# Pool engine's set-up of the block-diagonal work tiles before the RWKV pair loop

A Trainium2 kernel in raw Bass, reviewed for correctness before it was run.

## The reference

~~~python
import jax, jax.numpy as jnp
from jax import lax
import numpy as np
D_MODEL = 1024
BATCH = 1
SEQ = 512
DEPTH = 2
CHUNK = 64
N_MEM = 256
HEAD_DIM = 64
N_HEADS = D_MODEL // HEAD_DIM
DECAY_LORA = 64
AAA_LORA = 64
GATE_LORA = 128
GN_EPS = 64e-5
N_MIX = 6
SB_BLOCK = 128
X_HEADS = 4
X_HEAD_DIM = D_MODEL // X_HEADS
N_GROUPS = 4
EXPERTS_PER_GROUP = 8
TOP_K = 2
D_EXPERT = 256
NORM_EPS = 1e-6
N_RWKV = (DEPTH + 1) // 2
N_SB = DEPTH // 2
kernel_name = "rwkv7_stickbreak_memx_hmoe_trunk"
def _rms_norm(x, g):
    xf = x.astype(jnp.float32)
    y = xf * lax.rsqrt(jnp.mean(xf * xf, axis=-1, keepdims=True) + NORM_EPS)
    return (y * g.astype(jnp.float32)).astype(x.dtype)
def _rwkv7_time_mix(h, mix, wr, wk, wv, w0, w1, w2, a0, a1, a2, g1, g2,
                    k_k, k_a, r_k, lnx_w, lnx_b, wo):
    B, S, C = h.shape
    H, N = N_HEADS, HEAD_DIM
    f32 = jnp.float32
    dt = h.dtype
    h_prev = jnp.pad(h, ((0, 0), (1, 0), (0, 0)))[:, :-1]
    dx = h_prev - h
    xr, xw, xk, xv, xa, xg = [h + dx * mix[i] for i in range(N_MIX)]
    r = (xr @ wr).astype(f32)
    k = (xk @ wk).astype(f32)
    v = (xv @ wv).astype(f32)
    w_log = -jax.nn.softplus(-(w0 + jnp.tanh(xw @ w1) @ w2).astype(f32)) - 0.5
    decay = jnp.exp(-jnp.exp(w_log))
    a = jax.nn.sigmoid((a0 + (xa @ a1) @ a2).astype(f32))
    g = jax.nn.sigmoid(xg @ g1) @ g2
    kk = (k * k_k).reshape(B, S, H, N)
    kk = kk / jnp.maximum(jnp.linalg.norm(kk, axis=-1, keepdims=True), 1e-12)
    k = k * (1.0 + (a - 1.0) * k_a)
    rh = r.reshape(B, S, H, N)
    kh = k.reshape(B, S, H, N)
    vh = v.reshape(B, S, H, N)
    bh = kk * a.reshape(B, S, H, N)
    dh = decay.reshape(B, S, H, N)
    def to_chunks(t):
        return jnp.moveaxis(t, 1, 0).reshape(S // CHUNK, CHUNK, B, H, N)
    def frame_step(state, inp):
        r_t, d_t, k_t, v_t, kk_t, b_t = inp
        sa = jnp.einsum('bhvk,bhk->bhv', state, -kk_t)
        state = (state * d_t[:, :, None, :]
                 + sa[..., None] * b_t[:, :, None, :]
                 + v_t[..., None] * k_t[:, :, None, :])
        y_t = jnp.einsum('bhvk,bhk->bhv', state, r_t)
        return state, y_t
    def chunk_step(state, inp_chunk):
        return lax.scan(frame_step, state, inp_chunk)
    state0 = jnp.zeros((B, H, N, N), f32)
    _, y = lax.scan(chunk_step, state0,
                    (to_chunks(rh), to_chunks(dh), to_chunks(kh), to_chunks(vh),
                     to_chunks(kk), to_chunks(bh)))
    y = jnp.moveaxis(y.reshape(S, B, H, N), 0, 1)
    mu = jnp.mean(y, axis=-1, keepdims=True)
    var = jnp.mean(jnp.square(y - mu), axis=-1, keepdims=True)
    y = ((y - mu) * lax.rsqrt(var + GN_EPS)).reshape(B, S, C) * lnx_w + lnx_b
    bonus = jnp.sum(rh * kh * r_k, axis=-1, keepdims=True) * vh
    y = y + bonus.reshape(B, S, C)
    return (y * g).astype(dt) @ wo
def _stick_breaking_attention(h, wqkv, wo):
    B, S, C = h.shape
    H, N = N_HEADS, HEAD_DIM
    f32 = jnp.float32
    qkv = (h @ wqkv).reshape(B, S, 3, H, N).astype(f32)
    q = qkv[:, :, 0] * (N ** -0.5)
    k = qkv[:, :, 1]
    v = qkv[:, :, 2]
    outs = []
    for blk in range(S // SB_BLOCK):
        q0 = blk * SB_BLOCK
        end = q0 + SB_BLOCK
        z = jnp.einsum('bthd,bshd->bhts', q[:, q0:end], k[:, :end])
        t_idx = q0 + jnp.arange(SB_BLOCK)[:, None]
        s_idx = jnp.arange(end)[None, :]
        before = s_idx < t_idx
        log_fail = jnp.where(before, jax.nn.log_sigmoid(-z), 0.0)
        later = lax.cumsum(log_fail, axis=3, reverse=True) - log_fail
        att = jnp.where(before, jnp.exp(jax.nn.log_sigmoid(z) + later), 0.0)
        outs.append(jnp.einsum('bhts,bshd->bthd', att, v[:, :end]))
    o = jnp.concatenate(outs, axis=1).reshape(B, S, C)
    return o.astype(h.dtype) @ wo
def _memory_cross_attention(h, mem_k, mem_v, wq, wo):
    B, S, C = h.shape
    q = (h @ wq).reshape(B, S, X_HEADS, X_HEAD_DIM)
    scores = jnp.einsum('bthd,bmhd->bhtm', q, mem_k).astype(jnp.float32) * (X_HEAD_DIM ** -0.5)
    p = jax.nn.softmax(scores, axis=-1).astype(h.dtype)
    o = jnp.einsum('bhtm,bmhd->bthd', p, mem_v).reshape(B, S, C)
    return o @ wo
def _hierarchical_moe(h, wg, bg, we, be, w1, w3, w2):
    B, S, C = h.shape
    G, E = N_GROUPS, EXPERTS_PER_GROUP
    f32 = jnp.float32
    t = h.reshape(B * S, C)
    g_logits = (t @ wg).astype(f32) + bg
    g_prob = jax.nn.softmax(g_logits, axis=-1)
    group = jnp.argmax(g_logits, axis=-1)
    p_group = jnp.take_along_axis(g_prob, group[:, None], axis=-1)
    e_logits = ((t @ we).astype(f32) + be).reshape(-1, G, E)
    e_sel = jnp.take_along_axis(e_logits, group[:, None, None], axis=1)[:, 0]
    top_val, top_idx = lax.top_k(e_sel, TOP_K)
    top_w = jax.nn.softmax(top_val, axis=-1) * p_group
    gate_e = jnp.sum(jax.nn.one_hot(top_idx, E, dtype=f32) * top_w[..., None], axis=1)
    gate = jax.nn.one_hot(group, G, dtype=f32)[:, :, None] * gate_e[:, None, :]
    y = jnp.zeros((B * S, C), f32)
    for gi in range(G):
        hid = jax.nn.silu(jnp.einsum('td,edf->tef', t, w1[gi])) * jnp.einsum('td,edf->tef', t, w3[gi])
        hid = hid * gate[:, gi, :, None].astype(hid.dtype)
        y = y + jnp.einsum('tef,efd->td', hid, w2[gi]).astype(f32)
    return y.astype(h.dtype).reshape(B, S, C)
def setup_inputs(seed: int = 0) -> dict:
    key = jax.random.key(seed)
    ks = iter(jax.random.split(key, 48))
    f32 = jnp.float32
    C, H, N = D_MODEL, N_HEADS, HEAD_DIM
    G, E, F = N_GROUPS, EXPERTS_PER_GROUP, D_EXPERT
    def nrm(shape, scale):
        return jax.random.normal(next(ks), shape, f32) * scale
    def gain(shape):
        return 1.0 + nrm(shape, 0.02)
    return {
        "x": nrm((BATCH, SEQ, C), 1.0),
        "mem": nrm((BATCH, N_MEM, C), 1.0),
        "norm_mix": gain((DEPTH, C)),
        "norm_cross": gain((DEPTH, C)),
        "norm_ffn": gain((DEPTH, C)),
        "norm_mem": gain((C,)),
        "norm_final": gain((C,)),
        "rw_mix": jax.random.uniform(next(ks), (N_RWKV, N_MIX, C), f32),
        "rw_wr": nrm((N_RWKV, C, C), C ** -0.5),
        "rw_wk": nrm((N_RWKV, C, C), C ** -0.5),
        "rw_wv": nrm((N_RWKV, C, C), C ** -0.5),
        "rw_w0": jax.random.uniform(next(ks), (N_RWKV, C), f32, -2.5, 1.0),
        "rw_w1": nrm((N_RWKV, C, DECAY_LORA), C ** -0.5),
        "rw_w2": nrm((N_RWKV, DECAY_LORA, C), 0.5 * DECAY_LORA ** -0.5),
        "rw_a0": nrm((N_RWKV, C), 0.5),
        "rw_a1": nrm((N_RWKV, C, AAA_LORA), C ** -0.5),
        "rw_a2": nrm((N_RWKV, AAA_LORA, C), 0.5 * AAA_LORA ** -0.5),
        "rw_g1": nrm((N_RWKV, C, GATE_LORA), C ** -0.5),
        "rw_g2": nrm((N_RWKV, GATE_LORA, C), GATE_LORA ** -0.5),
        "rw_kk": 1.0 + nrm((N_RWKV, C), 0.1),
        "rw_ka": 1.0 + nrm((N_RWKV, C), 0.1),
        "rw_rk": nrm((N_RWKV, H, N), 0.1),
        "rw_lnx_w": gain((N_RWKV, C)),
        "rw_lnx_b": nrm((N_RWKV, C), 0.02),
        "rw_wo": nrm((N_RWKV, C, C), C ** -0.5),
        "sb_wqkv": nrm((N_SB, C, 3 * C), C ** -0.5),
        "sb_wo": nrm((N_SB, C, C), C ** -0.5),
        "xa_wq": nrm((DEPTH, C, C), C ** -0.5),
        "xa_wkv": nrm((C, 2 * C), C ** -0.5),
        "xa_wo": nrm((DEPTH, C, C), C ** -0.5),
        "moe_wg": nrm((DEPTH, C, G), C ** -0.5),
        "moe_bg": nrm((DEPTH, G), 0.01),
        "moe_we": nrm((DEPTH, C, G * E), C ** -0.5),
        "moe_be": nrm((DEPTH, G * E), 0.01),
        "moe_w1": nrm((DEPTH, G, E, C, F), C ** -0.5),
        "moe_w3": nrm((DEPTH, G, E, C, F), C ** -0.5),
        "moe_w2": nrm((DEPTH, G, E, F, C), F ** -0.5),
    }
def reference(x, mem, norm_mix, norm_cross, norm_ffn, norm_mem, norm_final,
              rw_mix, rw_wr, rw_wk, rw_wv, rw_w0, rw_w1, rw_w2, rw_a0, rw_a1, rw_a2,
              rw_g1, rw_g2, rw_kk, rw_ka, rw_rk, rw_lnx_w, rw_lnx_b, rw_wo,
              sb_wqkv, sb_wo, xa_wq, xa_wkv, xa_wo,
              moe_wg, moe_bg, moe_we, moe_be, moe_w1, moe_w3, moe_w2):
    B = mem.shape[0]
    mem_kv = (_rms_norm(mem, norm_mem) @ xa_wkv).reshape(B, N_MEM, 2, X_HEADS, X_HEAD_DIM)
    mem_k = mem_kv[:, :, 0]
    mem_v = mem_kv[:, :, 1]
    h = x
    for i in range(DEPTH):
        hn = _rms_norm(h, norm_mix[i])
        j = i // 2
        if i % 2 == 0:
            h = h + _rwkv7_time_mix(hn, rw_mix[j], rw_wr[j], rw_wk[j], rw_wv[j],
                                    rw_w0[j], rw_w1[j], rw_w2[j], rw_a0[j], rw_a1[j], rw_a2[j],
                                    rw_g1[j], rw_g2[j], rw_kk[j], rw_ka[j], rw_rk[j],
                                    rw_lnx_w[j], rw_lnx_b[j], rw_wo[j])
        else:
            h = h + _stick_breaking_attention(hn, sb_wqkv[j], sb_wo[j])
        h = h + _memory_cross_attention(_rms_norm(h, norm_cross[i]), mem_k, mem_v,
                                        xa_wq[i], xa_wo[i])
        h = h + _hierarchical_moe(_rms_norm(h, norm_ffn[i]), moe_wg[i], moe_bg[i],
                                  moe_we[i], moe_be[i], moe_w1[i], moe_w3[i], moe_w2[i])
    return _rms_norm(h, norm_final)
_drawn_inputs = setup_inputs
def setup_inputs(seed=0):
    import zlib
    import numpy as np
    out = dict(_drawn_inputs(seed))
    spreads = {}
    factors = {'norm_cross': 5.488, 'norm_final': 7.486, 'moe_bg': 3.335, 'moe_be': 4.36}
    for name, (base, spread) in spreads.items():
        noise = np.random.default_rng([zlib.crc32(name.encode()), seed]).standard_normal(out[name].shape)
        drawn = base * np.exp(spread * noise) if base else spread * noise
        out[name] = __import__('jax').numpy.asarray(drawn.astype(out[name].dtype))
    for name, factor in factors.items():
        out[name] = (out[name] * factor).astype(out[name].dtype)
    return out
~~~

## The kernel before

This version passed the check below.

Parts that the change does not touch are left out, as marked.

~~~python
from contextlib import ExitStack
import concourse.bass as bass
from concourse import mybir
F32 = mybir.dt.float32
I32 = mybir.dt.int32
ALU = mybir.AluOpType
ACT = mybir.ActivationFunctionType
AX = mybir.AxisListType
P = 128
C = 1024
T = 512
NT = T // P
KC = C // P
NPAIR = KC
HD = 64
CH = 64
NCH = T // CH
M = 256
XH = 4
XD = C // XH
G, E = 4, 8
NE = G * E
F = 256
BLK = 64
NOVER = (2 * T - NE) // BLK
NBLK = NE + NOVER
EPS = 1e-6
GN_EPS = 64e-5
DECAY_C = float(2.718281828459045 ** -0.5)
XSCALE = float(XD) ** -0.5
BIG = 1e30
NO_ROW = 1024
RING = 3
PLAN = [
# ... lines 35 to 43 left out
NBANK = 4
SEVEN = ["wr", "wk", "wv", "rwo", "xq0", "xo0", "sq", "sk", "sv", "so", "xq1", "xo1"]
SEVEN_T = ["wr", "wk", "wv", "xq0", "sq", "sk", "xq1"]
SEVEN_BANKS = [0, 1, 2, 3, 0, 1, 0, 1, 0, 2, 3, 1, 2, 3]
TILE_DONE = [8, 10, 11, 13]
SUMS_BEFORE = {_name: 8 * _j - (4 if _j > SEVEN.index("sk") else 0) for _j, _name in enumerate(SEVEN)}
FIRST, OWNER, BANK_OF, PREVIOUS = {}, [], [], []
# ... lines 51 to 63 left out
UNITS = ["wr", "wr", "wk", "wk", "wv", "wv",
# ... lines 65 to 67 left out
STEPS = [("XRa", "B"), ("RbXT", "B"), ("A", "F"), ("C", "F"), ("X2T", "B"), ("R2", "B"), ("RW", "F"), ("VaT", "F"),
         ("R3", "B"), ("Q2", "F"), ("QZ", "F"), ("WV", "F"), ("RPG", "B"), ("H", "B"), ("Q4TZ2", "F"), ("Q4", "F"),
         ("BK", "F"), ("YL", "B"), ("Q8", "F"), ("Z3", "F"), ("Z4", "F")]
STEP_NO = {}
# ... lines 72 to 76 left out
ACT_OUTS = [("xra", "B"), ("xt", "B"), ("rb", "B"), ("r2", "B"), ("v", "F"), ("at", "F"), ("r3", "B"), ("q2", "F"),
            ("q2t", "F"), ("wv", "F"), ("h0", "B"), ("h1", "B"), ("q4tz2", "F"), ("bk", "F"), ("z3", "F"), ("z4", "F"),
            ("y", "B")]
VEC_OUTS = [("rbt", "F"), ("mdt", "F"), ("md", "F"), ("nf", "F"), ("x2ti", "B"), ("rw", "F"), ("zo", "F"), ("rpp", "B"),
            ("gt0", "B"), ("gt1", "B"), ("q4", "F"), ("q8i", "F")]
ACT_NO, VEC_NO = {}, {}
# ... lines 83 to 90 left out
def trunk(nc, A, out, scratch):
    ctx = ExitStack()
    with ctx:
        def sb(name, shape, dt=F32):
            return ctx.enter_context(nc.sbuf_tensor(name, shape, dt))
        sems = {}
        def S(name):
            if name not in sems:
                sems[name] = ctx.enter_context(nc.semaphore(name))
# ... lines 100 to 102 left out
        PS = ctx.enter_context(nc.psum_tensor("PS", [P, 8, 512], F32))
# ... lines 104 to 120 left out
        ARENA = 34 * 1024
# ... lines 122 to 135 left out
        K_ = at(0, [KC, T])
        R_ = at(4, [KC, T])
        V_ = at(8, [KC, T])
# ... lines 139 to 142 left out
        KK = at(12, [KC, T])
        SG = at(16, [KC, T])
        AS = at(20, [KC, T])
# ... lines 146 to 161 left out
        PC = sb("PC", [P, 2, NCH])
        gn_eps = sb("gn_eps", [P, 1])
        hW = h[:, :, :].rearrange("p t c -> p (t c)")
        S_ = hW[:, 0:512]
# ... lines 166 to 175 left out
        NM = 2 * NT
        BT = [at(28 + 0.5 * m, [T]) for m in range(2)]
        KT = [at(29 + 0.5 * m, [T]) for m in range(2)]
        GT = at(30, [NCH, P])
        Hs = at(31, [NCH, P])
        dPC = at(33.5, [NCH, HD])
        MI = at(24, [NM, P])
        NR = at(25, [NM, P])
# ... lines 184 to 187 left out
        RW = [unit(2 * m, NM, P) for m in range(2)]
        Vt = [unit(4 + m, NM, HD) for m in range(2)]
        RBK = [unit(6 + 3 * m, NM, 3 * HD) for m in range(2)]
        Q2 = unit(12, NM, HD)
        Z3 = Q2
        QZ = unit(13, NM, P)
# ... lines 194 to 196 left out
        XR = unit(19, NM, 3 * HD)
        R3 = unit(19, NM, P)
        XT = unit(22, NM, HD)
        X2TI = unit(23, NM, HD)
        Rpp = ringW[:, 512 * 23:512 * 24]
        YT = at(0, [KC, T])
# ... lines 203 to 270 left out
        SMALL = 16 * (7 + 1 + 7 + 6)
# ... lines 272 to 321 left out
        NORMS = [("mix0", NT), ("mem", M // P), ("cross0", NT), ("ffn0", NT), ("mix1", NT), ("cross1", NT),
                 ("ffn1", NT), ("final", NT)]
        WHOLE = [(n, c) for n, c in NORMS if n[:3] != "ffn"]
        NIDX = {n: j for j, (n, _) in enumerate(WHOLE)}
        TILE0 = {n: sum(c for _, c in WHOLE[:j]) for j, (n, _) in enumerate(WHOLE)}
        TPOSE0 = {"mix0": 0, "mem": KC}
        LATE = ["cross0", "ffn0", "mix1", "cross1", "ffn1"]
# ... lines 329 to 334 left out
        GAIN = {"mix0": 0, "cross0": 1, "ffn0": 2, "mix1": 3, "cross1": 4, "ffn1": 5, "mem": 6}
# ... lines 336 to 661 left out
        MIXES = [("w1", 1), ("a1", 4), ("g1", 5), ("wr", 0), ("wk", 2), ("wv", 3)]
        LORA_AT = {"w1": (0, 64), "a1": (64, 64), "g1": (128, 128)}
# ... lines 664 to 679 left out
            left_sums(vec, "wr", RK_S1)
            sums_T(vec, "wr", xm[1], RK_S1, RK_TS["wr"], R_)
            mix(4, *MIXES[4])
            last_sum(vec, "wr", xm[1], RK_TS["wr"])
            last_adds(vec, "wr", R_)
            left_sums(vec, "wk", RK_S1)
            sums_T(vec, "wk", xm[0], RK_S1, RK_TS["wk"], K_)
            mix(5, *MIXES[5])
            last_sum(vec, "wk", xm[0], RK_TS["wk"])
            last_adds(vec, "wk", K_)
        RK_S1 = at(8, [4, 512])
        WV_S1, WV_TS = at(28, [4, 512]), in_place(xm[1], at(30, [4, M]))
        RK_TS = {"wr": in_place(xm[1], at(10, [4, M])), "wk": in_place(xm[0], at(10, [4, M]))}
        def rwkv_proj_pe(pe):
            pe.wait_ge(S("small_in"), SMALL)
            pe.transpose(PS[:, 5, 0:7 * KC], prow[:, :], ident[0:7 * KC, 0:7 * KC]).then_inc(S("prm_turned"), 1)
            for n, (name, _) in enumerate(MIXES):
                def ready(e, k, n=n):
                    e.wait_ge(S("mixed"), KC * n + k + 1)
                x_ = xm[n % 2]
                g = FIRST[name]
                if name in LORA_AT:
                    o, m = LORA_AT[name]
                    bank_free(pe, g)
                    for k in range(KC):
                        ready(pe, k)
                        ins = pe.matmul(PS[HD:P, BANK_OF[g], :] if name == "a1" else PS[0:m, BANK_OF[g], :],
                                        l1[:, k, o:o + m], x_[:, k, :],
                                        start=(k == 0), stop=(k == KC - 1))
                    ins.then_inc(S("proj_filled"), 1)
                elif name == "wv":
                    rates_pe(pe)
                    seven_T_pe(pe, name, x_, WV_S1, WV_TS, ready, {(3, 1): lambda: norms_pe(pe)})
                else:
                    seven_T_pe(pe, name, x_, RK_S1, RK_TS[name], ready, {})
        def rwkv_proj_act(act):
            act.activation(twa[0:HD, :], group_out(act, FIRST["w1"])[0:HD, :], ACT.Tanh).then_inc(S("proj_out_A"), 1)
            act.activation(twa[HD:P, :], group_out(act, FIRST["a1"])[HD:P, :], ACT.Copy).then_inc(S("proj_out_A"), 1)
            act.activation(sg1[:, :], group_out(act, FIRST["g1"]), ACT.Sigmoid).then_inc(S("proj_out_A"), 1)
            T_out(act, "wr", R_)
            T_out(act, "wk", K_)
            rates_act(act)
            T_out(act, "wv", V_, range(2))
            act.wait_ge(S("pre_norm"), KC)
            act.activation(KK[:, :, :], KK[:, :, :], ACT.Sqrt).then_inc(S("kk_root"), 1)
            k2_step(act, 0)
            exponentials(act, 0)
            exponentials_of_gaps(act, 0)
            T_out(act, "wv", V_, range(2, 8))
        def prm_vec(vec):
            vec.wait_ge(S("prm_turned"), 1)
            vec.tensor_copy(prm[:, :, :], PS[:, 5, 0:7 * KC].rearrange("p (n j) -> p n j", n=7)).then_inc(S("prm_ready"), 1)
            vec.wait_ge(S("prm_ready"), 1)
            vec.tensor_scalar(one_ka[:, :], prm[:, 3, :], -1.0, 1.0, ALU.mult, ALU.add).then_inc(S("prm_ready"), 1)
        def rates_pe(pe):
            group_evacuated(pe, FIRST["a1"])
            for j in range(KC):
                if j >= 2:
                    pe.wait_ge(S("pre_sig"), 2 * j - 2)
                else:
                    xT_there(pe, "mix0", 6 + j)
                    pe.wait_ge(S("prm_ready"), 1)
                pe.matmul(PS[:, 4 + 2 * (j % 2), :], w2s[half(0), P * j:P * j + P], twa[half(0), :], start=True, stop=True)
                pe.matmul(PS[:, 5 + 2 * (j % 2), :], a2s[half(1), P * j:P * j + P], twa[half(1), :], start=True, stop=True)\
                    .then_inc(S("pre_filled"), 1)
        def norms_pe(pe):
            pe.wait_ge(S("pre_sig"), 2 * KC)
            for j in range(KC):
                pe.wait_ge(S("pre_sq"), j + 1)
                if j >= 4:
                    pe.wait_ge(S("pre_norm"), j - 3)
                pe.matmul(PS[:, 4 + j % 4, :], hones[:, :], KK[:, j, :], start=True, stop=True)\
                    .then_inc(S("pre_summed"), 1)
        def rates_act(act):
            act.wait_ge(S("prm_ready"), 2)
            act.wait_ge(S("mixed"), KC * len(MIXES))
            for j in range(KC):
                act.wait_ge(S("pre_filled"), j + 1)
                act.activation(SG[:, j, :], PS[:, 4 + 2 * (j % 2), :], ACT.Sigmoid, bias=prm[:, 0, j:j + 1])\
                    .then_inc(S("pre_sig"), 1)
                act.activation(AS[:, j, :], PS[:, 5 + 2 * (j % 2), :], ACT.Sigmoid, bias=prm[:, 1, j:j + 1])\
                    .then_inc(S("pre_sig"), 1)
            for j in range(KC):
                chunks_out(act, "wk", j // 2)
                act.activation(KK[:, j, :], K_[:, j, :], ACT.Square, scale=prm[:, 2, j:j + 1]).then_inc(S("pre_sq"), 1)
        def rwkv_pre_vec(vec):
            vec.memset(notfirst, 1.0).then_inc(S("notfirst_ready"), 1)
            vec.wait_ge(S("notfirst_ready"), 1)
            vec.memset(split(notfirst, [NCH, CH])[:, :, 0:1], 0.0).then_inc(S("notfirst_ready"), 1)
            vec.wait_ge(S("notfirst_ready"), 2)
            left_sums(vec, "wv", WV_S1)
            vec.wait_ge(S("pre_sig"), 2 * KC)
            sums(vec, 0)
            sums_T(vec, "wv", xm[1], WV_S1, WV_TS, V_)
            for j in range(KC):
                vec.wait_ge(S("pre_summed"), j + 1)
                vec.tensor_scalar(KK[:, j, :], PS[:, 4 + j % 4, :], 1e-24, None, ALU.max).then_inc(S("pre_norm"), 1)
            vec.wait_ge(S("kk_root"), 1)
            for j in range(KC):
                vec.reciprocal(KK[:, j, :], KK[:, j, :]).then_inc(S("kk_recip"), 1)
                vec.wait_ge(S("kk_recip"), j + 1)
                vec.scalar_tensor_tensor(out=KK[:, j, :], in0=K_[:, j, :], scalar=prm[:, 2, j:j + 1],
                                         in1=KK[:, j, :], op0=ALU.mult, op1=ALU.mult).then_inc(S("kk_ready"), 1)
            last_sum(vec, "wv", xm[1], WV_TS)
            last_adds(vec, "wv", V_)
        def half(hh):
            return slice(HD * hh, HD * hh + HD)
        def filled(eng, step, j):
            eng.wait_ge(S("rows0_filled"), STEP_NO[step, j] + 1)
            eng.wait_ge(S("rows1_filled"), STEP_NO[step, j] + 1)
        def moved(eng, name, j):
            eng.wait_ge(S("pair_act_out" if (name, j) in ACT_NO else "pair_vec_out"),
                        ACT_NO[name, j] if (name, j) in ACT_NO else VEC_NO[name, j])
        def two_banks(b, lo, n, w):
            return PS[:, 2 * b:2 * b + 2, lo:lo + n * w].rearrange("p k (t d) -> p k t d", t=n)
        def eight(m):
            return m.rearrange("p (k t) d -> p k t d", k=2)
        def spread(m, w):
            return m.unsqueeze(1).unsqueeze(1).to_broadcast([P, 2, NT, w])
        def sums(vec, p):
            if p:
                vec.wait_ge(S("pi_ready"), p)
                vec.wait_ge(S("pc_ready"), p)
                vec.wait_ge(S("gap_before"), p)
                vec.wait_ge(S("gap_after"), p)
                vec.wait_ge(S("b2k2_ready"), 2 * p)
            vec.tensor_tensor_scan(S_, notfirst, SG[:, p, :], 0.0, ALU.mult, ALU.add).then_inc(S("sum_ready"), 1)
            vec.wait_ge(S("sum_ready"), p + 1)
            s3 = split(S_, [NCH, CH])
            vec.tensor_tensor(split(Pe, [NCH, CH]), s3, s3[:, :, CH - 1:CH].to_broadcast([P, NCH, CH]),
                              ALU.subtract).then_inc(S("gap_after"), 1)
        def factor_b(vec, p):
            vec.wait_ge(S("k2_ready"), p + 1)
            vec.wait_ge(S("pi_ready"), p + 1)
            vec.tensor_tensor(KT[p % 2], k2, Pi, ALU.mult).then_inc(S("factors"), 1)
            vec.wait_ge(S("b_ready"), p + 1)
            vec.tensor_tensor(BT[p % 2], bb, Pi, ALU.mult).then_inc(S("factors"), 1)
        def factor_rk(vec, p):
            vec.wait_ge(S("gap_before"), p + 1)
            vec.scalar_tensor_tensor(out=SG[:, p, :], in0=R_[:, p, :], scalar=prm[:, 4, p:p + 1], in1=k2,
                                     op0=ALU.mult, op1=ALU.mult).then_inc(S("factors"), 1)
        def factor_a(vec, p):
            vec.wait_ge(S("pp_ready"), p + 1)
            vec.wait_ge(S("b_ready"), p + 1)
            vec.scalar_tensor_tensor(out=KK[:, p, :], in0=KK[:, p, :], scalar=-1.0, in1=Pp,
                                     op0=ALU.mult, op1=ALU.mult).then_inc(S("factors"), 1)
        def factor_r(vec, p):
            vec.wait_ge(S("pf_ready"), p + 1)
            vec.wait_ge(S("factors"), 5 * p + 3)
            vec.tensor_tensor(R_[:, p, :], R_[:, p, :], Pf, ALU.mult).then_inc(S("factors"), 1)
        def k2_step(act, p):
            if p:
                act.wait_ge(S("factors"), 5 * p)
                act.wait_ge(S("b2k2_ready"), 2 * p)
            act.activation(k2, AS[:, p, :], ACT.Identity, bias=one_ka[:, p:p + 1], scale=prm[:, 3, p:p + 1])\
                .then_inc(S("k2_step"), 1)
        def exponentials(act, p):
            act.wait_ge(S("sum_ready"), p + 1)
            if p:
                act.wait_ge(S("factors"), 5 * p)
            act.activation(Pi, S_, ACT.Exp, scale=DECAY_C).then_inc(S("pi_ready"), 1)
            act.activation(Pf, S_, ACT.Exp, scale=-DECAY_C).then_inc(S("pf_ready"), 1)
            if p >= 2:
                act.wait_ge(S("dpc_ready"), p - 1)
            act.activation(PC[:, p % 2, :], split(S_, [NCH, CH])[:, :, CH - 1], ACT.Exp, scale=-DECAY_C)\
                .then_inc(S("pc_ready"), 1)
        def exponentials_of_gaps(act, p):
            act.wait_ge(S("gap_before"), p + 1)
            act.activation(Pp, Pp, ACT.Exp, scale=-DECAY_C).then_inc(S("pp_ready"), 1)
            act.wait_ge(S("gap_after"), p + 1)
            act.activation(Pe, Pe, ACT.Exp, scale=DECAY_C).then_inc(S("pe_ready"), 1)
        def pair_pool(pool):
            def gaps_and_keys(p):
                pool.wait_ge(S("sum_ready"), p + 1)
                if p:
                    pool.wait_ge(S("factors"), 5 * p)
                pool.tensor_tensor(Pp, S_, SG[:, p, :], ALU.subtract).then_inc(S("gap_before"), 1)
                pool.wait_ge(S("k2_step"), p + 1)
                pool.tensor_tensor(k2, k2, K_[:, p, :], ALU.mult).then_inc(S("k2_ready"), 1)
                pool.wait_ge(S("kk_ready"), p + 1)
                pool.wait_ge(S("b2k2_ready"), 2 * p)
                pool.tensor_tensor(bb, KK[:, p, :], AS[:, p, :], ALU.mult).then_inc(S("b_ready"), 1)
            def decays(j):
                pool.wait_ge(S("pc_ready"), j + 1)
                if j:
                    moved(pool, "gt1", j - 1)
                pool.tensor_tensor(dPC, ident2[:, :].unsqueeze(1).to_broadcast([P, NCH, HD]),
                                   PC[:, j % 2, :].unsqueeze(2).to_broadcast([P, NCH, HD]), ALU.mult)\
                    .then_inc(S("dpc_ready"), 1)
            def state_keys(p):
                pool.wait_ge(S("pe_ready"), p + 1)
                pool.wait_ge(S("b_ready"), p + 1)
                pool.wait_ge(S("k2_ready"), p + 1)
                pool.tensor_tensor(AS[:, p, :], bb, Pe, ALU.mult).then_inc(S("b2k2_ready"), 1)
                pool.tensor_tensor(K_[:, p, :], k2, Pe, ALU.mult).then_inc(S("b2k2_ready"), 1)
            gaps_and_keys(0)
            decays(0)
            state_keys(0)
            pool.wait_ge(S("proj_filled"), FIRST["wv"] + 14)
            pool.memset(GT, 0.0).then_inc(S("zeros_ready"), 1)
            pool.memset(Hs, 0.0).then_inc(S("zeros_ready"), 1)
            pool.tensor_copy(MI[:, :, HD:P], ident2[:, :].unsqueeze(1).to_broadcast([P, NM, HD]))\
                .then_inc(S("zeros_ready"), 1)
            for it in range(-1, NPAIR):
                p = it + 2
                if p < NPAIR:
                    gaps_and_keys(p)
                if 0 <= it < NPAIR - 1:
                    decays(it + 1)
                if p < NPAIR:
                    state_keys(p)
        def pair_act(act):
            def out(dst, src):
                act.activation(dst, src, ACT.Copy).then_inc(S("pair_act_out"), 1)
            for it in range(-1, NPAIR):
                W = banks_of(it)
                j, f, p = it, it + 1, it + 2
                if j >= 0:
                    filled(act, "XRa", j)
                    out(eight(XR[:, :, 0:P]), two_banks(W[0], 0, NT, P))
                    filled(act, "RbXT", j)
                    out(eight(XT), two_banks(W[1], NT * HD, NT, HD))
                    out(eight(XR[:, :, P:3 * HD]), two_banks(W[1], 0, NT, HD))
                    filled(act, "R2", j)
                    out(eight(R2), two_banks(W[1], 0, NT, P))
                if f < NPAIR:
                    filled(act, "VaT", f)
                    out(eight(Vt[f % 2]), two_banks(W[3], 0, NT, HD))
                    out(eight(NR[:, :, HD:P]), two_banks(W[3], NT * HD, NT, HD))
                if p < NPAIR:
                    k2_step(act, p)
                if j >= 0:
                    filled(act, "R3", j)
                    out(eight(R3), two_banks(W[0], 0, NT, P))
                if f < NPAIR:
                    filled(act, "Q2", f)
                    out(eight(Q2), two_banks(W[1], 0, NT, HD))
                    filled(act, "QZ", f)
                    moved(act, "zo", f)
                    out(eight(QZ[:, :, 0:HD]), two_banks(W[2], 0, NT, P)[:, :, :, 0:HD])
                    filled(act, "WV", f)
                    out(eight(WVt), two_banks(W[3], 0, NT, HD))
                if j >= 0:
                    filled(act, "H", j)
                    if j == 0:
                        act.wait_ge(S("zeros_ready"), 3)
                    for a in range(2):
                        out(Hs.rearrange("p (t q) d -> p q t d", q=2)[half(a), :, :, half(a)],
                            two_banks(W[1], 0, NT, HD)[half(a)])
                if f < NPAIR:
                    filled(act, "Q4TZ2", f)
                    out(eight(Q4TZ2), two_banks(W[2], 0, NT, P))
                if p < NPAIR:
                    exponentials(act, p)
                if f < NPAIR:
                    filled(act, "BK", f)
                    out(eight(RBK[f % 2][:, :, HD:3 * HD]), two_banks(W[3], 0, NT, P))
                    filled(act, "Z3", f)
                    out(eight(Z3), two_banks(W[3], 0, NT, HD))
                if p < NPAIR:
                    exponentials_of_gaps(act, p)
                if f < NPAIR:
                    filled(act, "Z4", f)
                    out(eight(Z4), two_banks(W[2], 0, NT, HD))
                if j >= 0:
                    act.wait_ge(S("y_filled"), j + 1)
                    out(K_[:, j, :].rearrange("p (t q d) -> p q t d", q=2, d=HD), two_banks(W[0], 0, NT, HD))
        def pair_vec(vec):
            factor_b(vec, 0)
            factor_rk(vec, 0)
            factor_a(vec, 0)
            factor_r(vec, 0)
            eye = spread(ident2[:, :], HD)
            for it in range(-1, NPAIR):
                W = banks_of(it)
                j, f, p = it, it + 1, it + 2
                if f < NPAIR:
                    filled(vec, "A", f)
                    products = two_banks(W[2], 0, NT, P)
                    vec.tensor_tensor(eight(RBK[f % 2][:, :, 0:HD]), products[:, :, :, 0:HD], spread(mU64i, HD), ALU.mult)\
                        .then_inc(S("pair_vec_out"), 1)
                    vec.tensor_tensor(eight(MI[:, :, 0:HD]), products[:, :, :, HD:P], spread(mU16s, HD),
                                      ALU.mult).then_inc(S("pair_vec_out"), 1)
                    filled(vec, "C", f)
                    vec.tensor_tensor(eight(Md), two_banks(W[3], 0, NT, HD), spread(mL16s, HD), ALU.mult)\
                        .then_inc(S("pair_vec_out"), 1)
                    vec.tensor_tensor(eight(NR[:, :, 0:HD]), two_banks(W[3], 0, NT, HD), spread(mLoff, HD), ALU.mult)\
                        .then_inc(S("pair_vec_out"), 1)
                if j >= 0:
                    filled(vec, "X2T", j)
                    vec.tensor_tensor(eight(X2TI), two_banks(W[0], 0, NT, HD), eye, ALU.add)\
                        .then_inc(S("pair_vec_out"), 1)
                if f < NPAIR:
                    filled(vec, "RW", f)
                    vec.tensor_tensor(eight(RW[f % 2]), two_banks(W[2], 0, NT, P), spread(mRW, P), ALU.mult)\
                        .then_inc(S("pair_vec_out"), 1)
                if p < NPAIR:
                    sums(vec, p)
                if f < NPAIR:
                    filled(vec, "QZ", f)
                    vec.tensor_tensor(eight(QZ[:, :, HD:P]), two_banks(W[2], 0, NT, P)[:, :, :, HD:P], eye, ALU.add)\
                        .then_inc(S("pair_vec_out"), 1)
                if j >= 0:
                    filled(vec, "RPG", j)
                    read, decayed = [two_banks(W[0], 0, NT, P)[:, :, :, HD * m:HD * m + HD] for m in range(2)]
                    vec.tensor_tensor(Rpp.rearrange("p (t q d) -> p q t d", q=2, d=HD), read,
                                      R_[:, j, :].rearrange("p (t q d) -> p q t d", q=2, d=HD), ALU.add)\
                        .then_inc(S("pair_vec_out"), 1)
                    vec.wait_ge(S("dpc_ready"), j + 1)
                    if j == 0:
                        vec.wait_ge(S("zeros_ready"), 3)
                    for a in range(2):
                        vec.tensor_tensor(GT.rearrange("p (t q) d -> p q t d", q=2)[half(a), :, :, half(a)],
                                          decayed[half(a)],
                                          dPC.rearrange("p (t q) d -> p q t d", q=2)[half(a)], ALU.add)\
                            .then_inc(S("pair_vec_out"), 1)
                if f < NPAIR:
                    filled(vec, "Q4", f)
                    vec.tensor_copy(eight(Q4), two_banks(W[3], 0, NT, HD)).then_inc(S("pair_vec_out"), 1)
                def state(c):
                    if j >= 0:
                        moved(vec, "h1", j)
                        vec.wait_ge(S("state_filled"), (NCH - 2) * j + c)
                        vec.tensor_tensor(Hs[:, c, :], PS[:, 2 * W[1] + 1, P * (c % 2):P * (c % 2) + P], Hs[:, c, :], ALU.add)\
                            .then_inc(S("state_out"), 1)
                state(1)
                if p < NPAIR:
                    factor_b(vec, p)
                state(2)
                if p < NPAIR:
                    factor_rk(vec, p)
                state(3)
                if f < NPAIR:
                    filled(vec, "Q8", f)
                    vec.tensor_tensor(eight(Q8I), two_banks(W[2], 0, NT, HD), eye, ALU.add).then_inc(S("pair_vec_out"), 1)
                state(4)
                if f < NPAIR:
                    vec.wait_ge(S("bonus_filled"), f + 1)
                    vec.tensor_tensor(V_[:, f, :], V_[:, f, :], PS[:, 2 * W[1], :], ALU.mult).then_inc(S("bonus_out"), 1)
                state(5)
                if p < NPAIR:
                    factor_a(vec, p)
                state(6)
                if p < NPAIR:
                    factor_r(vec, p)
        def pair_pe(pe):
            ra = arena[:, 0:4 * 8192].rearrange("p (x y) -> p x y", y=8192)
            def quads(emit):
                for t in range(NT):
                    for r, c in ((0, 0), (1, 1), (0, 1), (1, 0)):
                        ins = emit(t, r, c)
                        if t == NT - 1 and r != c:
                            ins.then_inc(S(f"rows{r}_filled"), 1)
            def mm(out, lhs, rhs, start=True):
                return pe.matmul(out, lhs, rhs, start=start, stop=True, skip_group_check=True)
            def chunk(t, q):
                return slice(P * t + CH * q, P * t + CH * q + CH)
            def eye(r):
                return ident2[half(r), :]
            def at_chunk(m, r, n, lo=0, hi=HD):
                return m[half(r), n, lo:hi]
            group_evacuated(pe, FIRST["wv"] + 11)
            group_evacuated(pe, FIRST["wv"] + 13)
            pe.wait_ge(S("pre_norm"), KC)
            pe.wait_ge(S("zeros_ready"), 3)
            for it in range(-1, NPAIR):
                W = banks_of(it)
                j, f = it, it + 1
                closing, opening = j >= 0, f < NPAIR
                def spot(w, t, r, c, width, lo=0):
                    return PS[half(c), 2 * W[w] + r, lo + width * t:lo + width * t + width]
                def own(w, m, lo, hi, at_lo, width):
                    step = width if at_lo == 0 else P
                    for r, c in ((0, 0), (1, 1), (0, 1), (1, 0)):
                        d = PS[half(c), 2 * W[w] + r, 0:NT * step].rearrange("p (t d) -> p t d", t=NT)
                        mm(d[:, :, at_lo:at_lo + hi - lo], eye(r), m[half(r), NT * c:NT * c + NT, lo:hi])
                def turn_tile(w, r, lo, tile):
                    return pe.transpose(PS[:, 2 * W[w] + r, lo:lo + HD], tile, eye(r))
                if closing:
                    moved(pe, "z4", j)
                    quads(lambda t, r, c: mm(spot(0, t, r, c, P), at_chunk(Z4, r, NT * c + t),
                                             at_chunk(NR, r, NT * (r ^ c) + t, 0, P)))
                    pe.wait_ge(S("bonus_out"), j + 1)
                    def rb_xt(t, r, c):
                        mm(spot(1, t, r, c, HD), at_chunk(Z4, r, NT * c + t), at_chunk(WVt, r, NT * c + t))
                        return mm(spot(1, t, r, c, HD, NT * HD), at_chunk(NR, r, NT * (r ^ c) + t),
                                  at_chunk(Z4, r, NT * c + t))
                    quads(rb_xt)
                def rk_chunk(r, t, c):
                    lo = 4096 + 512 * f + P * t + CH * c
                    return ra[half(r), 0:2, lo:lo + CH]
                if opening:
                    pe.wait_ge(S("factors"), 5 * f + 5)
                    def first_products(t, r, c):
                        both = spot(2, t, r, c, P)
                        if r == 0:
                            return mm(both, BT[f % 2][half(r), chunk(t, c)], rk_chunk(r, t, c))
                        mm(both[:, 0:HD], BT[f % 2][half(r), chunk(t, c)], R_[half(r), f, chunk(t, c)])
                        return mm(both[:, HD:P], BT[f % 2][half(r), chunk(t, r ^ c)], KK[half(r), f, chunk(t, r ^ c)])
                    quads(first_products)
                    if j >= 1:
# ... lines 1081 to 1141 left out
                def state(c):
                    if closing:
# ... lines 1144 to 1146 left out
                        else:
                            pe.wait_ge(S("state_out"), (NCH - 2) * j + c - 1)
                        pe.matmul(PS[:, 2 * W[1] + 1, P * (c % 2):P * (c % 2) + P], GT[:, c, :], Hs[:, c - 1, :],
                                  start=True, stop=True).then_inc(S("state_filled"), 1)
                state(1)
# ... lines 1152 to 1188 left out
                if closing:
                    filled(pe, "YL", j)
                    for c in range(1, NCH):
                        if c == NCH - 1:
                            pe.wait_ge(S("state_out"), (NCH - 2) * j + c - 1)
                        ins = pe.matmul(PS[:, 2 * W[0] + c % 2, HD * (c // 2):HD * (c // 2) + HD], Hs[:, c - 1, :],
                                        Rpp[:, CH * c:CH * c + CH], start=False, stop=(c == NCH - 1),
                                        skip_group_check=True)
                    ins.then_inc(S("y_filled"), 1)
        GPRE = FIRST["gate"]
# ... lines 1199 to 1254 left out
        RWO_SUMS = at(4, [4, 512]), at(6, [4, 2 * P])
# ... lines 1256 to 1340 left out
        XO_SUMS = at(20, [4, 512]), at(15, [4, 2 * P])
# ... lines 1342 to 1411 left out
        NDEEP = 3
# ... lines 1413 to 1420 left out
        NU = NPAIR * NT
        SQ_S1, SQ_TS = at(24, [4, 512]), [at(m, [4, M]) for m in range(4)]
        SV_SUMS = at(24, [4, 512]), at(26, [4, 2 * P])
# ... lines 1424 to 1582 left out
        SO_SUMS = at(4, [4, 512]), at(6, [4, 2 * P])
# ... lines 1584 to 1587 left out
        NPE = NE // 2
# ... lines 1589 to 1612 left out
        OB = at(32.9375, [NT, 2, NPE])
        OS = at(22.75, [NT, 2, P])
# ... lines 1615 to 1642 left out
        NCOL = NPE + NOVER
# ... lines 1644 to 1651 left out
        NSTEP = 76
# ... lines 1653 to 1763 left out
        def moe_choice_vec(vec, l):
# ... lines 1765 to 1775 left out
            def group_and_first(t):
# ... lines 1777 to 1786 left out
                O = O12[:, 0, t, :]
                first_equal(O, mel, v1[:, c], s1[:, c], w32[:, :])
                do(vec.tensor_scalar(O, O, s1[:, c], None, ALU.is_equal))
            def second(t):
                c = slice(t, t + 1)
                O = O12[:, 1, t, :]
# ... lines 1793 to 2413 left out
_INS = ["x", "mem", "norm_mix", "norm_cross", "norm_ffn", "norm_mem", "norm_final",
# ... lines 2415 to 2418 left out
def kernel(**inputs):
# ... lines 2420 to 2424 left out
    for name in _INS:
        a = _np.ascontiguousarray(inputs[name])
        arrays[f"in_{name}"] = a
        aps[name] = nc.dram_tensor(f"in_{name}", a.shape, mybir.dt.from_np(a.dtype), kind="ExternalInput").ap()
    out = nc.dram_tensor("out_0", (1, T, C), F32, kind="ExternalOutput").ap()
    scratch = {
        "rows": nc.dram_tensor("normed_rows", (T, C), F32, kind="Internal").ap(),
        "blocks": nc.dram_tensor("expert_rows", (NBLK * BLK, C), F32, kind="Internal").ap(),
# ... lines 2433 to 2437 left out
~~~

## The change

Before the loop over head pairs, the Pool engine prepares the constant parts of the tiles that the loop fills: zeros in the state-transition tile and an identity in the right half of `MI`. The edit shortens this preparation by dropping the zero fill of `Hs`, since the Scalar engine writes the `H` results into `Hs` for every pair and the Vector engine updates it chunk by chunk. Pool reaches its own loop one instruction sooner, with the rest of the schedule unchanged.

~~~diff
--- before.py
+++ after.py
@@ -876,9 +876,8 @@
             decays(0)
             state_keys(0)
             pool.wait_ge(S("proj_filled"), FIRST["wv"] + 14)
             pool.memset(GT, 0.0).then_inc(S("zeros_ready"), 1)
-            pool.memset(Hs, 0.0).then_inc(S("zeros_ready"), 1)
             pool.tensor_copy(MI[:, :, HD:P], ident2[:, :].unsqueeze(1).to_broadcast([P, NM, HD]))\
                 .then_inc(S("zeros_ready"), 1)
             for it in range(-1, NPAIR):
                 p = it + 2
~~~

## The check

The check is the build for the chip, then a run in the instruction-level simulator with its race detector on. The run must end, and the outputs must be finite and agree with the reference within bounds. The ways it can end:

A. it passes
B. a data race: two accesses to the same memory (SBUF, PSUM or DRAM) that nothing orders, a PSUM bank conflict among them
C. a semaphore race: a wait that different increments can meet, or an increment or clear that is not ordered with a wait and can change what the wait sees
D. deadlock or hang: instructions wait on each other for ever, whether the build finds the cycle, the simulator stops, or the run times out
E. NaN or inf turns up in an output or on the way
F. wrong values: finite, but they differ from the reference by more than the check allows
G. a read of memory that was never written or still holds another tile's data, or an access out of bounds
H. the build refuses the kernel: no space, an operand or instruction that the hardware rules do not allow, or a check of the builder such as low-precision accumulation
I. the chip stops the program with an error

## The review, before the run

**Semaphore `zeros_ready`: the riskiest item.** Before the edit, `pair_pool` raised it three times, once each for `pool.memset(GT, 0.0)`, `pool.memset(Hs, 0.0)` and the `pool.tensor_copy(MI[:, :, HD:P], ...)`. These stand outside the `for it in range(-1, NPAIR)` loop, so each runs once. After the edit two increments of 1 remain, and the final value is 2.

The visible waits are unchanged:
- `pair_pe`, before its loop: `pe.wait_ge(S("zeros_ready"), 3)`.
- `pair_act`, at `j == 0` before the `H` evacuation: `act.wait_ge(S("zeros_ready"), 3)`.
- `pair_vec`, at `j == 0` before the `GT` writes: `vec.wait_ge(S("zeros_ready"), 3)`.

All three ask for 3. The old total was exactly 3, which fits there being no other producer. `S(name)` returns one semaphore per name, so a further increment would have to stand in an omitted part. That would have made the old total 4. That is unlikely.

**Trace.** PE passes `group_evacuated(pe, FIRST["wv"] + 11)`, the one for `+ 13`, and `pre_norm >= 8`; the eight `pre_norm` increments in `rwkv_pre_vec` still occur. PE then stands at `zeros_ready >= 3` with the value 2. It issues no matmul of trip `it = -1`.

- Vector runs `factor_b(vec, 0)` to `factor_r(vec, 0)`, then stops at `filled(vec, "A", 0)`, because `rows0_filled` and `rows1_filled` come from PE's `quads`.
- Scalar stops at `filled(act, "VaT", 0)` on the same pair of semaphores.
- Pool enters its loop at `it = -1` and waits in `gaps_and_keys(1)` for `sum_ready >= 2`. That needs `sums(vec, 1)`, which Vector never reaches.

No engine left can raise `zeros_ready`, so the program cannot end. The waits in Scalar and Vector at `j == 0` would block in the same way, but PE blocks first.

**Contents of `Hs`.** Scalar writes only `[half(a), :, :, half(a)]`, the two diagonal 64 by 64 blocks of each chunk. The state matmul takes the whole `Hs[:, c - 1, :]` as moving operand, the state add covers all of `Hs[:, c, :]`, and the last product uses all of `Hs[:, c - 1, :]` as stationary operand.

The off-diagonal blocks therefore need the zeros that were removed. Without them, old arena contents would mix the two heads of a pair. `at(31, [NCH, P])` is arena space, so this could be stale finite data or unwritten bytes. Lowering the waits to 2 would expose this second fault. The run does not get that far.

**Checked and safe.**
- `GT` is still zeroed and `MI`'s identity half still written, both after `proj_filled >= FIRST["wv"] + 14`.
- `dpc_ready`, `k2_ready`, `b_ready` and `b2k2_ready` are untouched by the edit, and their counts for p = 0 still hold.
- No new access is added, so no new race or PSUM bank conflict arises before the stall. The Vector factors for p = 0 are ordered as before.
- Shapes, dtypes and operand rules are unchanged, so the instructions give the build nothing new to refuse.

**Least trusted place:** `pe.wait_ge(S("zeros_ready"), 3)` in `pair_pe`, against two remaining increments.

Chances: A 1%, B 1%, C 1%, D 93%, E 1%, F 2%, G 1%, H 0%, I 0%.

Forecast: D

## The result

The version deadlocked.

~~~text
DeadlockException: Deadlock detected!
simulate(): machine quiescent with 5 timeline(s) still parked — deadlock:
  core 0 I-11737: parked on SemWait { wait: SyncWait { sync_type: semaphore, id: 187, ant_name: Some("rows0_filled"), wait_mode: sem_ge_imm, wait_value: Some(1), wait_reg: None }, receive_overhead_ns: 11 }
  core 0 I-1394: parked on SemWait { wait: SyncWait { sync_type: semaphore, id: 187, ant_name: Some("rows0_filled"), wait_mode: sem_ge_imm, wait_value: Some(4), wait_reg: None }, receive_overhead_ns: 4 }
  core 0 I-3599: parked on SemWait { wait: SyncWait { sync_type: semaphore, id: 149, ant_name: Some("zeros_ready"), wait_mode: sem_ge_imm, wait_value: Some(3), wait_reg: None }, receive_overhead_ns: 12 }
  core 0 I-653: parked on SemWait { wait: SyncWait { sync_type: semaphore, id: 139, ant_name: Some("sum_ready"), wait_mode: sem_ge_imm, wait_value: Some(2), wait_reg: None }, receive_overhead_ns: 8 }
  core 0 I-93: parked on SemWait { wait: SyncWait { sync_type: semaphore, id: 110, ant_name: Some("y_filled"), wait_mode: sem_ge_imm, wait_value: Some(8), wait_reg: None }, receive_overhead_ns: 0 }
  The program has branches, so an instruction said to be still to come may never run.
  Core 0: PE is stuck at I-3599 (EventSemaphore, just before kernel.py:1033): zeros_ready (Sem149) is 2 and must be >= 3. Everything found on this core that adds to it has run; PL I-651 (TensorCopy, kernel.py:880) is the last in program order.
  Core 0: PL is stuck at I-653 (EventSemaphore, just before kernel.py:856): sum_ready (Sem139) is 1 and must be >= 2. DVE I-11752 (TensorScalarPtr, kernel.py:806) would add 1, but comes 10 instructions after I-11737, where DVE is stuck; 6 more instructions would add to it.
  Core 0: DVE is stuck at I-11737 (EventSemaphore, just before kernel.py:958): rows0_filled (Sem187) is 0 and must be >= 1. PE I-3621 (Matmult, kernel.py:1033) would add 1, but comes 22 instructions after I-3599, where PE is stuck; 167 more instructions would add to it.
  Core 0: ACT is stuck at I-1394 (EventSemaphore, just before kernel.py:892): rows0_filled (Sem187) is 0 and must be >= 4. PE I-3621 (Matmult, kernel.py:1033) would add 1, but comes 22 instructions after I-3599, where PE is stuck; 167 more instructions would add to it.
  Core 0: SP is stuck at I-93 (DMACopy, kernel.py:275): y_filled (Sem110) is 0 and must be >= 8. PE I-4298 (Matmult, kernel.py:1193) would add 1, but comes 661 instructions after I-3599, where PE is stuck; 7 more instructions would add to it.
~~~

## The repair

A later version passed the same check. Against the failing version:

~~~diff
--- before.py
+++ after.py
@@ -843,18 +843,20 @@
                 act.wait_ge(S("dpc_ready"), p - 1)
             act.activation(PC[:, p % 2, :], split(S_, [NCH, CH])[:, :, CH - 1], ACT.Exp, scale=-DECAY_C)\
                 .then_inc(S("pc_ready"), 1)
         def exponentials_of_gaps(act, p):
             act.wait_ge(S("gap_before"), p + 1)
             act.activation(Pp, Pp, ACT.Exp, scale=-DECAY_C).then_inc(S("pp_ready"), 1)
             act.wait_ge(S("gap_after"), p + 1)
             act.activation(Pe, Pe, ACT.Exp, scale=DECAY_C).then_inc(S("pe_ready"), 1)
         def pair_pool(pool):
+            pool.wait_ge(S("pre_filled"), KC)
+            pool.memset(Hs, 0.0).then_inc(S("zeros_ready"), 1)
             def gaps_and_keys(p):
                 pool.wait_ge(S("sum_ready"), p + 1)
                 if p:
                     pool.wait_ge(S("factors"), 5 * p)
                 pool.tensor_tensor(Pp, S_, SG[:, p, :], ALU.subtract).then_inc(S("gap_before"), 1)
                 pool.wait_ge(S("k2_step"), p + 1)
                 pool.tensor_tensor(k2, k2, K_[:, p, :], ALU.mult).then_inc(S("k2_ready"), 1)
                 pool.wait_ge(S("kk_ready"), p + 1)
                 pool.wait_ge(S("b2k2_ready"), 2 * p)
~~~

## Why

**The fault.** The edit removed `pool.memset(Hs, 0.0).then_inc(S("zeros_ready"), 1)` and left every wait on that semaphore at its old value. Two producers remain in `pair_pool`, the memset of `GT` and the `tensor_copy` into `MI[:, :, HD:P]`. Both stand outside the `for it` loop, so each runs once and adds 1. The final value is 2. `pair_pe`, `pair_act` and `pair_vec` all wait for 3.

**Order of events.** In Pool's program the two increments come before its loop, and both ran. The tool names PL I-651, the `TensorCopy`, as the last producer in program order and says "Everything found on this core that adds to it has run". In PE's program `pe.wait_ge(S("zeros_ready"), 3)` comes before the first trip of its loop, and PE is stuck there at I-3599 with the value 2. No producer is still to come. The root is a wait whose producers have all run; the other stalls follow from it.

- Vector finishes the four factor calls for pair 0 and enters trip `it = -1`, where f = 0. It stops at `filled(vec, "A", f)`, which needs `rows0_filled` >= 1. The increment comes from PE's `quads`, which stands after I-3599.
- Scalar, in the same trip, skips the `j >= 0` block and stops at `filled(act, "VaT", f)`. The steps of class `"F"` up to it are A, C, RW and VaT, which fits the printed wait value 4.
- Pool enters trip `it = -1` with p = 1. In `gaps_and_keys(1)` it waits for `sum_ready` >= 2. The second increment is in `sums(vec, 1)`, which in Vector's program comes after the wait where Vector is stuck.
- SP waits for `y_filled` >= 8, raised by PE at the end of closing trips.

**The repair.** Its second added line, `pool.memset(Hs, 0.0).then_inc(S("zeros_ready"), 1)`, brings the total back to 3. All printed waits ask for 3, so the order of the three increments does not matter. This cures the fault and does not merely silence the check. The zeros return along with the increment, and the products need them. Scalar writes only the diagonal blocks `[half(a), :, :, half(a)]` of `Hs`, while the state matmul, the state add and the last product use whole `Hs[:, c, :]` slabs.

The memset now stands at the head of `pair_pool`, ahead of `gaps_and_keys(0)` and of the wait on `proj_filled`. The other added line, `pool.wait_ge(S("pre_filled"), KC)`, takes no part in the count. It orders the earlier memset after the eight `rates_pe` iterations, each of which adds 1. In PE's program those come before `pair_pe`, and their printed waits name nothing that Pool raises, so the new wait closes no visible cycle.

The move itself is a scheduling choice. `GT` at unit 30 lies on the space given to `WV_TS`, `at(30, [4, M])`, and keeps the later wait. `Hs` at unit 31 lies past it. The smallest repair is to restore the deleted line where it stood, which gives the version that passed the check.

**Not settled.** The earlier user of unit 31, and so whether the `pre_filled` wait is necessary, cannot be read from the printed lines. Lowering the three waits to 2 without the memset was not run. By the code it would leave the off-diagonal blocks of `Hs` unzeroed; whether that would appear as an unwritten read, NaN or finite wrong values is open.

## On a chip

Yes, it would hang on a chip as well: the semaphore can reach only 2 and PE waits for 3, whatever the timing. This rests on the code's counts and on the Trainium skill's "Debugging Trainium Hangs", which lists unsatisfiable semaphore waits as a cause of kernel hangs. No chip run is shown.

## The review in hindsight

The review forecast D and was right. The deciding step was to treat the deleted line as a producer as well as a fill: "After the edit two increments of 1 remain, and the final value is 2", set against three unchanged waits for 3. It then placed PE's wait before the first trip and followed Vector, Scalar and Pool to the waits that the tool later printed: `filled(vec, "A", 0)`, `filled(act, "VaT", 0)` and `sum_ready >= 2`.

That no other producer existed was an inference from the old total of 3. The tool's value of 2, with its sentence that everything found on this core that adds to the semaphore has run, confirms it.

The review also kept the missing zeros in `Hs` apart from the first failure and said that the run would not reach them. The repair restores the fill, which agrees with that reading, though no run tests it alone.

## What to carry to other kernels

When an instruction that carries `then_inc` is deleted, recount that semaphore over all producers and compare the total with every wait on every engine. Lowering the waits is safe only if the instruction's data effect is also unneeded, so check whether the later writers cover the whole region that is read, not just some blocks of it. In a deadlock report, look first for the parked wait whose producers have all run: here the other stalls followed from that one.
